# A change to a kernel

A Trainium2 kernel in raw Bass. Each change is traced through the code before it is run; then its result is given, and at the end why.

## The inputs

From the reference program:

~~~python
D_MODEL = 1024
BATCH = 1
SEQ = 512
DEPTH = 2
N_EVEN = (DEPTH + 1) // 2
N_ODD = DEPTH // 2
D_FF = 2816
RMS_EPS = 1e-6
ROPE_THETA = 10000.0
GLA_HEADS = 4
GLA_DK = 64
GLA_DV = 128
GLA_GATE_RANK = 16
GLA_GATE_TAU = 16.0
GLA_CHUNK = 64
POOL_WINDOWS = (2, 4, 8, 16)
POOL_GROUPS = 4
POOL_GROUP_DIM = 128
POOL_DIM = POOL_GROUPS * POOL_GROUP_DIM
ATT_HEADS = 8
ATT_KV_HEADS = 2
ATT_HEAD_DIM = 128
IDX_HEADS = 4
IDX_DIM = 64
TOPK_MAX = 256
Q_BLOCK = 128
EVEN_SIZES = (GLA_HEADS * GLA_DK, GLA_HEADS * GLA_DK, GLA_HEADS * GLA_DV, GLA_HEADS * GLA_DV, GLA_GATE_RANK, POOL_DIM)
EVEN_IN = sum(EVEN_SIZES)
EVEN_SPLITS = tuple(int(s) for s in np.cumsum(EVEN_SIZES)[:-1])
EVEN_MIX = GLA_HEADS * GLA_DV + POOL_DIM
ODD_SIZES = (ATT_HEADS * ATT_HEAD_DIM, ATT_KV_HEADS * ATT_HEAD_DIM, ATT_KV_HEADS * ATT_HEAD_DIM, IDX_HEADS * IDX_DIM, IDX_DIM, IDX_HEADS)
ODD_IN = sum(ODD_SIZES)
ODD_SPLITS = tuple(int(s) for s in np.cumsum(ODD_SIZES)[:-1])
CHUNK = 64
def setup_inputs(seed=0):
    out = dict(first_inputs(seed))
    for name, value in second_inputs(seed + 1).items():
        if name != "x":
            out[name + "_2"] = value
    return out
def setup_inputs(seed=0):
    import zlib
    import numpy as np
    out = dict(_drawn_inputs(seed))
    spreads = {}
    factors = {'ffn1_norm': 3.213,
     'ffn2_norm': 4.175,
     'gla_out_norm': 14.901,
     'pool_scale': 10.645,
     'final_norm': 2.782,
     'ada_b_2': 3.18,
     'a_norm_w_2': 3.113,
     'b_qn_w_2': 8.0,
     'b_kn_w_2': 8.0}
    for name, (base, spread) in spreads.items():
        noise = np.random.default_rng([zlib.crc32(name.encode()), seed]).standard_normal(out[name].shape)
        drawn = base * np.exp(spread * noise) if base else spread * noise
        out[name] = __import__('jax').numpy.asarray(drawn.astype(out[name].dtype))
    for name, factor in factors.items():
        out[name] = (out[name] * factor).astype(out[name].dtype)
    return out
~~~

## The kernel

This version passes the check below. Parts that the changes do not touch are left out, as marked.

~~~python
from contextlib import ExitStack
import concourse.bass as bass
from concourse import mybir
ALU = mybir.AluOpType
ACT = mybir.ActivationFunctionType
AX = mybir.AxisListType
F32 = mybir.dt.float32
F32R = mybir.dt.float32r
I32 = mybir.dt.int32
P = 128
T = 512
D = 1024
KT = D // P
TT = T // P
FF = 2816
FT = FF // P
# ... lines 17 to 19 left out
ROPE_THETA = 10000.0
# ... lines 21 to 25 left out
POOL_GROUPS = 4
# ... lines 27 to 31 left out
FOX_HEADS, FOX_DH = 16, 64
INV_BLOCK = 16
INV_PART = 64
RAW, SPLIT, BANKS = 4, 4, 4
AHEAD = 3
# ... lines 37 to 47 left out
BASE, _b, _t = {}, 0, 0
for _n, _nb, _nt in STAGES:
    BASE[_n] = (_b, _t)
# ... lines 51 to 55 left out
        first = BASE[f"ffn{f}"][0] + AHEAD
# ... lines 57 to 60 left out
R_FFN1, R_MIX, R_FFN2, R_FINAL, R_NORM2, R_FINAL2 = 0, 16, 32, 48, 56, 72
R_GLAN, R_POOLS, R_GATEB, R_GDNN, R_C, R_QN, R_KN, R_INV128, R_INV64 = 80, 84, 88, 90, 91, 99, 100, 101, 102
R_CONV, R_ADAB = P, 2 * P
class Steps:
    def __init__(self, sem, names, lead=0):
        self.sem, self.names, self.n, self.lead = sem, list(names), len(names), lead
# ... lines 67 to 73 left out
    def after(self, name, turn=0):
# ... lines 75 to 79 left out
def first_and_second_block(nc, a, out):
    with ExitStack() as ctx:
        def sem(name):
            return ctx.enter_context(nc.semaphore(name))
# ... lines 84 to 88 left out
        hres = sb("hres", KT * T)
        x_hi, x_lo = sb("x_hi", KT * T, F32R), sb("x_lo", KT * T, F32R)
# ... lines 91 to 111 left out
        ident, ones, ones64 = sb("ident", P), sb("ones", P), sb("ones64", P)
        swap128, swap64 = sb("swap128", P), sb("swap64", P)
        not_above, in_block, off_block = sb("not_above", P), sb("in_block", P), sb("off_block", P)
        par = sb("par", 3 * P)
        ada_hi = nc.alloc_sbuf_tensor_at("ada_hi", [P, T], F32, offset=cursor[0])
        chunk_T = sb("chunk_T", P)
        gate_w = sb("gate_w", 256, parts=16)
# ... lines 119 to 122 left out
        pool_w = sb("pool_w", POOL_GROUPS * P)
        small = sb("small", 80)
        eps_c, half_pi, nfox_b, dt_b, neg_a, eps2_c, eps_q = (small[:, k:k + 1] for k in range(7))
# ... lines 126 to 131 left out
        stage_rows = [tile(f"stage_rows{k}", 16 + k) for k in range(3)]
        x_in = tile("x_in", 0, 8)
        causal = tile("causal", 20)[:, 0:P]
        bank = [ctx.enter_context(nc.psum_tensor(f"bank{k}", [P, T], F32)) for k in range(8)]
        w_loaded = [sem(f"w_loaded{s}") for s in range(RAW)]
        part_loaded = sem("part_loaded")
        w_hi_done = sem("w_hi_done")
# ... lines 139 to 148 stand in the diff
        mean_done, std_done, rs_done = sem("mean_done"), sem("std_done"), sem("rs_done")
        diag_done, rstd_in_bank, rstd_done = sem("diag_done"), sem("rstd_in_bank"), sem("rstd_done")
        final_in_bank = sem("final_in_bank")
        xn_done, x_hi_done, x_ready = sem("xn_done"), sem("x_hi_done"), sem("x_ready")
# ... lines 153 to 162 left out
        def load_raw(sp, raw, src, i=0, n=0, cols=(0, P), kts=KT):
            sp.wait_ge(w_lo_done, raw + 1 + i * n)
            dst = w_raw[raw % RAW].rearrange("p (k c) -> p k c", c=P)[:, 0:kts, cols[0]:cols[1]]
            sp.dma_start(dst, src).then_inc(w_loaded[raw % RAW], 16)
        def load(sp, b, src, i=0, n=0, cols=(0, P), kts=KT):
            load_raw(sp, raw_of(b), src, i, n, cols, kts)
        def load_parts(sp, b, before, parts):
            raw = raw_of(b)
            sp.wait_ge(w_lo_done, raw + 1)
            for k, (src, (c0, c1)) in enumerate(parts):
                dst = w_raw[raw % RAW].rearrange("p (k c) -> p k c", c=P)[:, :, c0:c1]
                if k < len(parts) - 1:
                    sp.dma_start(dst, src).then_inc(part_loaded, 16)
                    sp.wait_ge(part_loaded, 16 * (before + k + 1))
                else:
                    sp.dma_start(dst, src).then_inc(w_loaded[raw % RAW], 16)
        def loaded(raw, i=0, n=0):
            return w_loaded[raw % RAW], 16 * (raw // RAW + 1) + i * (16 * n // RAW)
        def split_hi(act, b, i=0, n=0, raws=None):
            raw = raw_of(b)
            act.wait_ge(*loaded(raw, i, n if raws is None else raws))
            act.wait_ge(block_done, b + 1 + i * n)
            act.activation(w_hi[b % SPLIT][:], w_raw[raw % RAW][:], ACT.Copy).then_inc(w_hi_done, 1)
        def split_lo(dve, b, i=0, n=0):
            dve.wait_ge(w_hi_done, b + 1 + i * n)
            s = b % SPLIT
            dve.tensor_tensor(w_lo[s][:], w_raw[raw_of(b) % RAW][:], w_hi[s][:].bitcast(F32), ALU.subtract).then_inc(w_lo_done, 1)
        def products(pe, b, out, rhs_hi, rhs_lo, kts, first, last, i=0, n=0, part=None, parts=2, raws=None):
            if not part:
                pe.wait_ge(w_lo_done, RAW + raw_of(b) + 1 + i * (n if raws is None else raws))
            s = b % SPLIT
            for kk, kt in enumerate(kts):
                if part is not None and kk // (KT // parts) != part:
                    continue
                w = slice(kk * P, kk * P + P)
                for m, (lhs, rhs) in enumerate(((w_hi[s], rhs_hi), (w_hi[s], rhs_lo), (w_lo[s], rhs_hi))):
                    mm = pe.matmul(out, lhs[:, w], rhs(kt), start=first and kk == 0 and m == 0,
                                   stop=last and kk == len(kts) - 1 and m == 2)
            if part is None or part == parts - 1:
                mm.then_inc(block_done, 1)
        def x_of(buf):
            return lambda kt: buf[:, kt * T:kt * T + T]
        def weight_cols(w, i, k0=0, k1=KT):
            return w.rearrange("(k p) n -> p k n", p=P)[:, k0:k1, i]
        def in_turns(eng, count, body):
# ... lines 208 to 214 left out
            for u in range(4 * turns, count):
                body(u, 0, 0)
        def project_sp(sp, w, b0, count, col0):
# ... lines 218 to 233 stand in the diff
                    for u in range(4):
                        one(u, i, 4)
                for u in range(count // 4 * 4, count):
                    one(u, 0, 0)
        def first_product(pe, run, b0, t0):
            pe.wait_ge(tile_free, t0 + 1)
            for k in range(KT):
                pe.wait_ge(x_ready, KT * run + k + 1)
                products(pe, b0, bank[t0 % BANKS][:], x_of(x_hi), x_of(x_lo), range(KT), True, True, part=k, parts=KT)
        def project_dve(dve, b0, t0, count, take):
            def one(u, i, n):
                split_lo(dve, b0 + u + AHEAD, i, n)
                dve.wait_ge(block_done, SPLIT + b0 + u + 1 + i * n)
                take(u + i * n, bank[(t0 + u) % BANKS][:]).then_inc(tile_free, 1)
# ... lines 248 to 250 left out
        def down_sp(sp, w, b0, kts):
            parts = cuts(kts)
# ... lines 253 to 265 left out
        def down_pe(pe, b0, t0, kts, hi, lo, h_sem, h_count):
            parts = cuts(kts)
# ... lines 268 to 275 left out
        def down_dve(dve, b0, t0, kts, scale, after=None):
            n = len(cuts(kts))
            for q in range(KT):
# ... lines 279 to 285 left out
                dve.scalar_tensor_tensor(r, bank[(t0 + q) % BANKS][:], s, r, ALU.mult, ALU.add).then_inc(tile_free, 1)
# ... lines 287 to 289 left out
        def square_act(act, r, k, ready, count0):
            act.wait_ge(ready, count0 + k)
            if k == 0:
                if r == W_NORM:
                    act.wait_ge(sw_made, 1)
                if r:
                    act.wait_ge(mean_done, r)
                act.wait_ge(*ada_idle(r))
            if k >= 3:
                act.wait_ge(sum_added, (KT - 2) * r + k - 2)
                if r == W_NORM:
                    act.wait_ge(sum_added_w, k - 2)
            x = hres[:, k * T:k * T + T]
            act.activation((sq[k % 2] if k else sumsq)[:], x, ACT.Square).then_inc(squared, 1)
            if r == W_NORM:
                act.activation((sq_w[k % 2] if k else sumsq_w)[:], x, ACT.Square, scale=sw[:, k:k + 1]).then_inc(squared_w, 1)
        def ada_idle(r):
            return ada_added, 1 + 3 * 4 * ADA_TURNS * (2 if r >= W_NORM else 1 if r >= 4 else 0)
        def sums_pool(pool, r):
            for k in range(1, KT - 1):
                pool.wait_ge(squared, KT * r + k + 1)
                if k > 1:
                    pool.wait_ge(sum_added, (KT - 2) * r + k - 1)
                pool.tensor_tensor(sumsq[:], sumsq[:], sq[k % 2][:], ALU.add).then_inc(sum_added, 1)
                if r == W_NORM:
                    pool.wait_ge(squared_w, k + 1)
                    if k > 1:
                        pool.wait_ge(sum_added_w, k - 1)
                    pool.tensor_tensor(sumsq_w[:], sumsq_w[:], sq_w[k % 2][:], ALU.add).then_inc(sum_added_w, 1)
        def mean_pe(pe, r):
# ... lines 320 to 322 left out
            if r == W_NORM:
                pe.wait_ge(sum_added_w, KT - 2)
                for t in range(TT):
                    pe.matmul(bank[4][:, TT + t:TT + t + 1], sumsq_w[:, t * P:t * P + P], ones[:, 0:1], start=False, stop=False, skip_group_check=True)
            pe.wait_ge(squared, KT * (r + 1))
            for t in range(TT):
                mm = pe.matmul(bank[4][:, t:t + 1], sq[1][:, t * P:t * P + P], ones[:, 0:1], start=False, stop=True, skip_group_check=True)
            if r == W_NORM:
                pe.wait_ge(squared_w, KT)
# ... lines 332 to 339 stand in the diff
                std = act.activation(std4[:, TT:2 * TT], bank[4][:, TT:2 * TT], ACT.Sqrt, bias=eps2_c, scale=1.0 / D)
            std.then_inc(std_done, 1)
        def rs_dve(dve, r):
# ... lines 343 to 359 left out
        def spread_pe(pe, r):
            if r == W_NORM:
                pe.wait_ge(diag_done, spreads(r) - 1)
                pe.matmul(bank[4][:], ones[:], diag[0][:], start=True, stop=True).then_inc(rstd_in_bank, 1)
                pe.wait_ge(diag_done, spreads(r))
                pe.matmul(bank[6][:], ones[:], diag[1][:], start=True, stop=True).then_inc(final_in_bank, 1)
            else:
                pe.wait_ge(diag_done, spreads(r))
                pe.matmul(bank[4][:], ones[:], diag[0][:], start=True, stop=True).then_inc(rstd_in_bank, 1)
        def fold_hi(act, gain, k, ready, count0):
            act.wait_ge(ready, count0 + k)
            x = slice(k * T, k * T + T)
            act.activation(x_hi[:, x], hres[:, x], ACT.Copy, scale=gain[:, k:k + 1]).then_inc(x_hi_done, 1)
# ... lines 373 to 377 left out
        def fold_dve(dve, gain, run, ready, count0):
            def after(k):
                dve.wait_ge(ready, count0 + k)
                dve.wait_ge(x_hi_done, KT * run + k + 1)
                x = slice(k * T, k * T + T)
                dve.scalar_tensor_tensor(x_lo[:, x], hres[:, x], gain[:, k:k + 1], x_hi[:, x].bitcast(F32),
                                         ALU.mult, ALU.subtract).then_inc(x_ready, 1)
            return after
        def weights_act(act):
            act.wait_ge(sw_squared, 1)
            act.activation(sw[:], sw[:], ACT.Sqrt, bias=eps_c).then_inc(sw_made, 1)
# ... lines 389 to 395 left out
        def norm_act(act, r, run, shift):
            std_act(act, r)
            for k in range(KT):
                act.wait_ge(xn_done, KT * (run - FOLDED) + k + 1)
                act.activation(x_hi[:, k * T:k * T + T], xn[k % 2][:], ACT.Identity, bias=shift[:, k:k + 1]).then_inc(x_hi_done, 1)
        def norm_dve(dve, r, run, gain, shift):
            spread_dve(dve, r)
            dve.wait_ge(rstd_in_bank, r + 1)
            def low(k):
                dve.wait_ge(x_hi_done, KT * run + k + 1)
                hi = x_hi[:, k * T:k * T + T].bitcast(F32)
                dve.scalar_tensor_tensor(x_lo[:, k * T:k * T + T], xn[k % 2][:], shift[:, k:k + 1], hi,
                                         ALU.add, ALU.subtract).then_inc(x_ready, 1)
            for k in range(KT):
                if k >= 2:
                    low(k - 2)
                    dve.wait_ge(x_ready, KT * run + k - 1)
# ... lines 413 to 415 left out
            low(KT - 1)
        def final_norm_dve(dve):
            dve.wait_ge(final_in_bank, 1)
            for k in range(KT):
                x = hres[:, k * T:k * T + T]
                dve.scalar_tensor_tensor(x, x, par[:, R_FINAL + k:R_FINAL + k + 1], bank[6][:], ALU.mult, ALU.mult).then_inc(normed, 1)
# ... lines 422 to 434 stand in the diff
                with sp.Fori(0, turns) as i:
                    for u in range(4):
                        own(AHEAD + u, i, 4, 8)
                        load_raw(sp, raw_of(b0 + AHEAD + u) + 1, weight_cols(a["ada_w_2"][m], bass.ds(i * (4 * P) + u * P, P)), i, 8)
            o0 = AHEAD + 4 * turns
            with sp.Fori(0, (2 * FT - o0) // 4) as i:
                for u in range(4):
                    own(o0 + u, i, 4, 4)
            for o in range(o0 + (2 * FT - o0) // 4 * 4, 2 * FT):
                own(o)
            down_sp(sp, wo, b0 + 2 * FT, FT)
# ... lines 446 to 470 left out
        def ada_column(pe, f, u, i=0, turns=0):
# ... lines 472 to 474 left out
            pe.matmul(bank[5][:, bass.ds(i * 4 + (4 * turns + u), 1)], ada_sum[u % 4][:], ones[:, 0:1], start=True, stop=True).then_inc(ada_summed, 1)
        def ada_dve(dve, f):
# ... lines 477 to 479 left out
            dve.tensor_tensor(mod[:, n * m:n * m + n], bank[5][:, 0:n], par[:, R_ADAB + n * m:R_ADAB + n * m + n], ALU.add).then_inc(mod_done, 1)
            dve.wait_ge(mod_done, m + 1)
            s = 3 * KT * m + KT
            dve.scalar_tensor_tensor(gain2[:, m * KT:m * KT + KT], mod[:, s:s + KT], 1.0,
                                     par[:, R_NORM2 + m * KT:R_NORM2 + m * KT + KT], ALU.add, ALU.mult).then_inc(gain_done, 1)
            if m == 0:
                dve.wait_ge(gain_done, 1)
# ... lines 487 to 496 stand in the diff
                        ada_column(pe, f, *column)
                    pe.wait_ge(tile_free, t0 + o + 1 + i * 4)
                    products(pe, b0 + o, bank[(t0 + o) % BANKS][:], x_of(x_hi), x_of(x_lo), range(KT), True, True, i, 4, raws=raws)
                first_product(pe, run, b0, t0)
                mean_pe(pe, r)
                one(1)
                spread_pe(pe, r)
                one(2)
                one(3)
                with pe.Fori(0, ADA_TURNS - 1) as i:
                    for u in range(4):
                        one(4 + u, i, raws=8, column=(u, i))
                for u in range(4):
                    one(4 * ADA_TURNS + u, column=(u, 0, ADA_TURNS - 1))
                with pe.Fori(0, FT // 2 - ADA_TURNS - 1) as i:
                    for u in range(4):
                        one(4 * ADA_TURNS + 4 + u, i)
            down_pe(pe, b0 + 2 * FT, t0 + 2 * FT, FT, h_hi, h_lo, h_ready, FT * f + FT)
# ... lines 515 to 521 left out
        def ffn_act(act, f, r, after):
            b0, t0 = BASE[f"ffn{f}"]
            folded_act(act, r)
            def turn(o0, raws, turn0, i, ada):
                for s in range(2):
                    pair = FT * f + 2 * turn0 + s + 1
                    split_hi(act, b0 + o0 + 2 * s + AHEAD, i, 4, raws)
                    act.wait_ge(tile_free, BANKS + t0 + o0 + 2 * s + 1 + i * 4)
                    act.activation(gate_s[s][:], gate_s[s][:], ACT.Silu).then_inc(silu_done, 1)
                    split_hi(act, b0 + o0 + 2 * s + 1 + AHEAD, i, 4, raws)
                    act.wait_ge(prod_done, pair + i * 2)
# ... lines 533 to 541 stand in the diff
                    o = o0 + 2 * s
                    split_lo(dve, b0 + o + AHEAD, i, 4)
                    if ada:
                        ada_multiply(dve, f, 2 * s, i)
                    dve.wait_ge(block_done, SPLIT + b0 + o + 1 + i * 4)
                    dve.tensor_tensor(gate_s[s][:], bank[(t0 + o) % BANKS][:], rstd[:], ALU.mult).then_inc(tile_free, 1)
                    split_lo(dve, b0 + o + 1 + AHEAD, i, 4)
                    if ada:
                        ada_multiply(dve, f, 2 * s + 1, i)
                    dve.wait_ge(block_done, SPLIT + b0 + o + 2 + i * 4)
                    dve.tensor_tensor(prod[s][:], bank[(t0 + o + 1) % BANKS][:], rstd[:], ALU.mult).then_inc(tile_free, 1)
                    dve.wait_ge(silu_done, pair + i * 2)
                    dve.wait_ge(tile_free, BANKS + t0 + o + 2 + i * 4)
                    dve.tensor_tensor(prod[s][:], prod[s][:], gate_s[s][:], ALU.mult).then_inc(prod_done, 1)
                    dve.wait_ge(h_hi_done, pair + i * 2)
                    h = col(i * 2 + 2 * turn0 + s)
                    dve.tensor_tensor(h_lo[:, h], prod[s][:], h_hi[:, h].bitcast(F32), ALU.subtract).then_inc(h_ready, 1)
            ffn_turns(dve, f, turn)
            if ada_of(f):
                ada_dve(dve, f)
            down_dve(dve, b0 + 2 * FT, t0 + 2 * FT, FT, 0.5, after)
# ... lines 563 to 568 left out
        class Gla:
# ... lines 570 to 598 left out
            pool = Steps(sem("gla_pool"), ["ones", "reset"] + [n for g in (3, 2, 1, 0) for n in gla_windows(g)])
# ... lines 600 to 618 left out
        def gla_pe(pe, run, r):
# ... lines 620 to 663 left out
            def squares_summed(h):
                pe.wait_ge(*G.act.after(f"sq{h}"))
                pe.wait_ge(*(G.act.after(f"ln{h - 2}") if h >= 2 else G.dve.after(f"add1{(6, 5)[h]}")))
                pe.matmul(bank[6 + h % 2][:], ones[:], G.o_sq[h % 2][:], start=True, stop=True).then_inc(*s.done(f"sum{h}"))
            def pooled(g):
                pe.wait_ge(*G.act.after(f"ln{5 - g}" if g >= 2 else f"oc{3 - g}"))
                pe.wait_ge(*G.pool.after(f"less{g}"))
                pe.matmul(gla_pooled(g)[:], pool_w[:, g * P:g * P + P], G.u[g][:], start=True, stop=True).then_inc(*s.done(f"pw{g}"))
# ... lines 672 to 677 left out
            pe.wait_ge(params_loaded, 16 * PARAM_LOADS)
            pe.wait_ge(*gla_taken("a"))
            for m in range(2):
                pe.matmul(bank[4 + m][:], gate_w[:, m * P:m * P + P], G.a_lr[0:16, :], start=True, stop=True).then_inc(*s.done(f"z{m}"))
# ... lines 682 to 720 left out
            def part(q, kts, first, last):
# ... lines 722 to 743 left out
        def gla_act(act, r, after):
# ... lines 745 to 789 left out
            def squares(*heads):
# ... lines 791 to 795 left out
                for h in heads:
                    act.activation(G.o_n[h][:], bank[4 + h % 2][:], ACT.Copy, scale=par[:, R_GLAN + h:R_GLAN + h + 1]).then_inc(*s.done(f"oc{h}"))
            def logarithms(*heads):
                for h in heads:
                    act.wait_ge(*G.pe.after(f"sum{h}"))
                    act.activation(G.o_rs[h][:], bank[6 + h % 2][:], ACT.Ln, bias=eps_c, scale=1.0 / P).then_inc(*s.done(f"ln{h}"))
# ... lines 802 to 824 left out
        def gla_dve(dve, r, after):
# ... lines 826 to 909 left out
            def low(h):
                dve.wait_ge(*G.act.after(f"hi{h}"))
                x = slice(h * T, h * T + T)
                dve.tensor_tensor(h_lo[:, x], G.out(h)[:], h_hi[:, x].bitcast(F32), ALU.subtract).then_inc(*s.done(f"lo{h}"))
# ... lines 914 to 929 left out
        def gla_pool(pool):
# ... lines 931 to 935 left out
            for g in (3, 2, 1, 0):
                pool.wait_ge(*gla_taken(f"u{g}"))
                src = G.u[g]
                for d in range(g + 1):
# ... lines 940 to 943 left out
                    src = dst
# ... lines 945 to 957 left out
        class Dsa:
            b0, t0 = BASE["dsa"]
            kk, wi, qi = tile("dsa_kk", 8), tile("dsa_wi", 9), [tile(f"dsa_qi{m}", 10 + m) for m in range(2)]
# ... lines 961 to 966 left out
            part = [tile(f"dsa_part{m}", (47, 46)[m]) for m in range(2)]
            part2 = [tile(f"dsa_part2{m}", (45, 21)[m]) for m in range(2)]
            straight = [tile(f"dsa_straight{m}", (47, 44)[m]) for m in range(2)]
            turned = [tile(f"dsa_turned{m}", (13, 15)[m]) for m in range(2)]
# ... lines 971 to 1034 left out
        def dsa_pe(pe, run, r):
# ... lines 1036 to 1090 left out
            def turned(u):
                keys = dsa_unit(u)[3]
                pe.wait_ge(*H.pool.after(f"pn{u}"))
                pe.wait_ge(*(H.act.after(f"pc{u - 2}") if u >= 2 else S.act.after(f"sw_{S.late[u - 2]}")))
                for k in range(keys // P):
                    mm = pe.transpose(bank[4 + u % 2][:, k * P:k * P + P], S.p[u % 4][:, k * P:k * P + P], ident[:])
                mm.then_inc(*H.pe.done(f"pt{u}"))
# ... lines 1098 to 1182 left out
        def dsa_dve(dve, r, after):
# ... lines 1184 to 1271 left out
            def low(n):
                t, _, g, _ = dsa_unit(n * DSA_GROUP)
                dve.wait_ge(*H.act.after(f"hi{n}"))
                dve.tensor_tensor(by_heads(h_lo, t, g), heads3(dsa_out(n)), by_heads(h_hi, t, g).bitcast(F32), ALU.subtract).then_inc(*H.dve.done(f"lo{n}"))
# ... lines 1276 to 1314 left out
        class Gdn:
# ... lines 1316 to 1322 left out
            C, inv, tmp = (gdn_blocks[:, k * P:k * P + P].rearrange("p (c i) -> p c i", i=INV_BLOCK) for k in range(3))
# ... lines 1324 to 1401 left out
        def first(h):
            return bank[(4, 7)[h]]
# ... lines 1404 to 1411 left out
        def gdn_sp(sp):
            G, w, wo, b0 = Gdn, a["a_w_in_2"][0], a["a_w_out_2"][0], Gdn.b0
# ... lines 1414 to 1452 left out
        def gdn_pe(pe, run):
# ... lines 1454 to 1470 left out
            def turned(out, x, step):
                for t in range(TT):
                    c = slice(t * P, t * P + P)
                    mm = pe.transpose(out[:, c], x[:, c], ident[:])
                mm.then_inc(*H.pe.done(step))
# ... lines 1476 to 1615 left out
        GDN_CONV = ("q", "k", "v0", "v1")
        def gdn_act(act, after):
# ... lines 1618 to 1707 left out
            def turn(j, p, i, at):
                pe, dve, pool, own = ((lambda n, S=S: act.wait_ge(*S.after(n, j))) for S in (H.pe, H.dve, H.pool, H.act))
                odd, more = 1 - gdn_odd(at), at.kind != "last"
                def run(step, out, src, f, **kw):
# ... lines 1712 to 1801 left out
        def gdn_dve(dve):
# ... lines 1803 to 1807 left out
            dve.scalar_tensor_tensor(G.x[r, :], G.x[r, :], 0.0, G.ax[r, :], ALU.max, ALU.add).then_inc(*s.done("sp"))
# ... lines 1809 to 1816 left out
            def conv(u, j, i, at, odd):
                dve.wait_ge(*at.through(GDN_CONV[u], i))
                dve.wait_ge(*N.act.after(f"cw{u}", j))
                c, src = gdn_conv(u, odd), at.bank(GDN_CONV[u])
                for d, n in ((1, "a"), (2, "b"), (3, None)):
                    if d > 1:
                        dve.wait_ge(*N.dve.after(f"c{'ab'[d - 2]}{u}", j))
                    ins = dve.scalar_tensor_tensor(c[:, d:T], src[:, 0:T - d], par[:, gdn_tap(3 - d, u, j)], c[:, d:T], ALU.mult, ALU.add)
# ... lines 1825 to 1846 left out
            for g in range(4):
                one = [P, 4, P // INV_BLOCK, INV_BLOCK]
                made = dve.tensor_copy(G.pick[g][:, :].rearrange("p (k b c) -> p k b c", k=4, c=INV_BLOCK),
# ... lines 1850 to 1865 left out
            def low(p):
                for h in range(2):
                    dve.wait_ge(*GdnOut.act.after(f"hi_{h}", p))
                    dve.tensor_tensor(G.o_lo[h][:], G.sq[h][:], G.o_hi[h][:].bitcast(F32), ALU.subtract).then_inc(*GdnOut.dve.done(f"lo_{h}"))
            def turn(j, p, i, at):
# ... lines 1871 to 1902 left out
                for k in range(GDN_STEPS):
                    rows = (second(1), second(0), first(0), first(1))[k // 4][:, (k % 4) * P:(k % 4) * P + P].rearrange("p (c i) -> p c i", i=INV_BLOCK)
# ... lines 1905 to 2102 left out
        def fox_next_pe(pe, n, j, m, i):
            F, N = Fox, FoxNext
            k, part = divmod(n, 4)
# ... lines 2106 to 2108 left out
            if n in (7, 10):
                k = (7, 10).index(n)
                pe.wait_ge(*N.act.after(f"sq_{'qk'[k]}", j))
                pe.matmul(fox_bank(m, k)[:], ones64[:], F.sq[k][:], start=True, stop=True).then_inc(*N.pe.done(f"sum_{'qk'[k]}"))
# ... lines 2113 to 2117 left out
        def fox_next_act(act, n, j, m, i, scored):
# ... lines 2119 to 2125 left out
            if n in (8, 11):
# ... lines 2127 to 2129 left out
                act.activation(F.sd[k][:], fox_bank(m, k)[:], ACT.Ln, bias=eps_c, scale=1.0 / FOX_DH).then_inc(*N.act.done(f"ln_{'qk'[k]}"))
# ... lines 2131 to 2150 left out
        def fox_next_dve(dve, n, j, m, i, scored):
# ... lines 2152 to 2155 left out
            def normed(k, x, row):
                n = "qk"[k]
                dve.wait_ge(*N.act.after(f"rs_{n}", j))
                dve.scalar_tensor_tensor(x[:], x[:], par[:, row:row + 1], F.sd[k][:], ALU.mult, ALU.mult).then_inc(*N.dve.done(f"n_{n}"))
# ... lines 2160 to 2189 left out
        def fox_next_pool(pool, j):
            F, N = Fox, FoxNext
            for h in range(2):
                r = fox_rows(h)[0]
                pool.wait_ge(*N.act.after(f"k2_{h}", j))
                pool.tensor_tensor(F.k3[h][r, :], F.k2[h][r, :].bitcast(F32), ones[r, 0:1].to_broadcast([64, T]), ALU.mult).then_inc(*N.pool.done(f"k3_{h}"))
        def fox_pe(pe, run):
# ... lines 2197 to 2200 left out
            def turn(j, i, m, last):
# ... lines 2202 to 2212 left out
                def turned(u):
                    h, b = divmod(u, TT)
                    if b == 0:
                        pe.wait_ge(*H.pool.after(f"pn{u + 3}", j))
                    pe.wait_ge(*(H.act.after(f"pc{u - 2}", j) if u >= 2 else H.act.after(f"ex{u + 6}", j)))
                    for t in range(b, TT):
                        mm = pe.transpose(bank[4 + u % 2][:, (t - b) * P:(t - b + 1) * P], fox_p(TT * h + t)[:, b * P:b * P + P], ident[:])
                    mm.then_inc(*H.pe.done(f"t{u}"))
# ... lines 2221 to 2260 left out
        def fox_act(act, after):
            F, N, H, s = Fox, FoxNext, FoxTurn, Fox.act
            act.sem_inc(H.act.sem, H.act.lead)
            project_act(act, F.b0, 1)
            act.wait_ge(tile_free, BANKS + F.t0 + 1)
            r = slice(0, P)
            act.activation(F.x[r, :], F.f[r, :], ACT.Identity, bias=nfox_b[r, :]).then_inc(*s.done("x"))
            act.activation(F.ax[r, :], F.f[r, :], ACT.Abs, bias=nfox_b[r, :]).then_inc(*s.done("ax"))
# ... lines 2269 to 2273 left out
            for n in range(16):
                if n == 8:
                    act.wait_ge(*F.dve.after("ones"))
# ... lines 2277 to 2301 left out
        def fox_dve(dve, after):
# ... lines 2303 to 2305 left out
            def forget():
# ... lines 2307 to 2309 left out
                dve.wait_ge(*F.pool.after("ones"))
# ... lines 2311 to 2317 left out
                for q in (32, 96):
                    low = dve.tensor_tensor(F.c_parts[q:q + 32, :], F.cum[q:q + 32, :], F.hi48[q:q + 32, :].bitcast(F32), ALU.subtract)
                low.then_inc(*s.done("parts"))
# ... lines 2321 to 2323 left out
                fill.then_inc(*s.done("ones"))
                dve.wait_ge(*s.after("ones"))
            dve.sem_inc(H.dve.sem, 1)
# ... lines 2327 to 2356 left out
        def fox_pool(pool):
            F, H = Fox, FoxTurn
            pool.wait_ge(tile_free, resid("gdn") + KT - 1)
            pool.memset(F.all_ones[:], 1.0).then_inc(*F.pool.done("ones"))
# ... lines 2361 to 2367 left out
            fox_turns(pool, turn)
        ROWS = [("ffn1_norm", R_FFN1), ("mix_norm", R_MIX), ("ffn2_norm", R_FFN2), ("final_norm", R_FINAL),
                ("norm_w_2", R_NORM2), ("final_norm_w_2", R_FINAL2), ("gla_out_norm", R_GLAN), ("pool_scale", R_POOLS),
# ... lines 2371 to 2413 stand in the diff
            def step(ins):
                made[0] += 1
                ins.then_inc(consts_made, 1)
                pool.wait_ge(consts_made, made[0])
            def keep(t, pattern, base, cm, op, fill):
                step(pool.affine_select(out=t, in_=t, pattern=pattern, compare_op=op, fill=fill, base=base, channel_multiplier=cm))
            for k in range(2):
# ... lines 2421 to 2433 stand in the diff
            keep(swap128[:], line, 64, 1, ALU.not_equal, 1.0)
            for b in range(4):
                keep(swap64[:, 32 * b:32 * b + 32], [[-1, 32]], (32 if b % 2 else -32) - 32 * b, 1, ALU.not_equal, 1.0 if b % 2 else -1.0)
            right = [[1, P]]
            keep(not_above[:], right, 0, -1, ALU.is_ge, NEG)
            keep(causal, line, 0, 1, ALU.is_ge, NEG)
# ... lines 2440 to 2448 left out
            step(pool.memset(chunk_T[:], 1.0))
            keep(chunk_T[:], [[1, P]], 0, -1, ALU.is_ge, 0.0)
            step(pool.memset(chunk_T[0:64, 64:P], 0.0))
            for g in range(POOL_GROUPS):
                w = 2 ** (g + 1)
                step(pool.memset(inv_count[:, 16 * g:16 * g + 16], 1.0 / w))
# ... lines 2455 to 2476 stand in the diff
            dve.sem_inc(ada_added, 1)
            dve.sem_inc(ada_summed, 4)
            dve.wait_ge(rows_zeroed, 1)
            dve.memset(eps_c, EPS)
# ... lines 2481 to 2502 stand in the diff
            dve.tensor_reduce(own_block[:], ident[:, :].rearrange("p (g b i) -> p b g i", g=P // INV_PART, i=INV_BLOCK), AX.XY, ALU.add)
            dve.tensor_copy(causal_r[:], causal)
        y_T, y = tile("y_T", 8, KT), tile("y", 30, KT)
        OUT_BANKS = (5, 7, 0, 2, 6, 1, 3, 5)
        def end_sp(sp):
            for b in range(BLOCKS, BLOCKS + AHEAD):
                load(sp, b, weight_cols(a["b_w_out_2"][0], slice(0, P)))
            for t in range(TT):
                for h in range(2):
                    sp.wait_ge(out_taken[h], t + 1)
                    x = slice(h * T, h * T + T)
                    sp.dma_start(out[0, t * P:t * P + P, x], y[:, t * D + h * T:t * D + h * T + T]).then_inc(out_stored, 16)
            sp.wait_ge(out_stored, 2 * 16 * TT)
# ... lines 2516 to 2521 stand in the diff
                square_act(act, r, k, tile_free, resid("fox"))
            return after
        def end_rows(eng, r, h, copy):
# ... lines 2525 to 2546 left out
        def resid(name):
            b0, t0 = BASE[name]
            nt = dict((n, t) for n, _, t in STAGES)[name]
            return BANKS + t0 + nt - KT + 1
        def gain(r):
            return par[:, r:r + KT]
# ... lines 2553 to 2559 stand in the diff
            dsa_sp(sp)
            ffn_sp(sp, 3, a["ffn2_wi"][1], a["ffn2_wo"][1])
            gdn_sp(sp)
# ... lines 2563 to 2584 left out
        def _(act):
            def fold(gain, r, name):
                return fold_act(act, gain, r, tile_free, resid(name))
# ... lines 2588 to 2590 left out
            ffn_act(act, 1, 2, fold(gain(R_FFN1 + KT), 3, "ffn1"))
            ffn_act(act, 2, 3, fold(gain(R_MIX + KT), 4, "ffn2"))
            weights_act(act)
            dsa_act(act, 4, fold(gain(R_FFN2 + KT), 5, "dsa"))
            ffn_act(act, 3, 5, squares_act(act, 6, "ffn3"))
            norm_act(act, 6, 6, mod[:, 0:KT])
# ... lines 2597 to 2611 stand in the diff
            dsa_dve(dve, 4, fold(gain(R_FFN2 + KT), 5, "dsa"))
            ffn_dve(dve, 3, 5, None)
            norm_dve(dve, 6, 6, gain2[:, 2 * KT:3 * KT], mod[:, 0:KT])
            gdn_dve(dve)
            norm_dve(dve, 7, 7, gain2[:, KT:2 * KT], mod[:, 3 * KT:4 * KT])
            fox_dve(dve, None)
            end_dve(dve, 8)
# ... lines 2619 to 2626 stand in the diff
            dsa_pe(pe, 4, 4)
            ffn_pe(pe, 3, 5, 5)
            mean_pe(pe, 6)
            spread_pe(pe, 6)
# ... lines 2631 to 2639 left out
def kernel(**inputs):
# ... lines 2641 to 2646 left out
    for name in _INS:
        v = _np.ascontiguousarray(inputs[name])
        arrays[f"in_{name}_dram"] = v
        args[name] = nc.dram_tensor(f"in_{name}_dram", v.shape, _mybir.dt.from_np(v.dtype), kind="ExternalInput").ap()
    inv = _np.concatenate([_np.float32(ROPE_THETA) ** (-_np.arange(0, d, 2, dtype=_np.float32) / _np.float32(d))
                           for d in (ATT_DH, IDX_DIM, IDX_DIM)]).astype(_np.float32)[None, :]
    arrays["in_inv_dram"] = inv
    args["inv"] = nc.dram_tensor("in_inv_dram", inv.shape, _mybir.dt.float32, kind="ExternalInput").ap()
# ... lines 2655 to 2658 left out
~~~

## The check

Each version is built for the chip and then run in the instruction-level simulator with its race detector on. The run must end, and the outputs must be finite and agree with the reference within bounds. A version can fail by a data race, a semaphore race, a deadlock, NaN or inf, wrong values, a read of memory that it has not written, or a refusal by the build. The simulator fills memory that was never written with NaN and refuses most reads of bytes that still belong to an earlier tile. The race detector takes semaphore waits and drains, with what follows from them, as order. Queue order serves between TensorE's matmuls and transposes, except in the row-tile case below; on another engine it does not order a compute instruction's write after an earlier compute instruction's read, whatever the distance. It also counts as data races, when nothing orders them, two engines on one PSUM bank and 32-partition quadrant, reads included; two matmuls from different row tiles of one tiling mode into one bank and quadrant; and two Pool instructions in which different Q7 cores both read or both write the same 16 partitions, the cores being counted from each operand's start partition. A wait on an engine's compute instruction covers its earlier compute instructions. Most reads of SBUF or PSUM bytes last written under another tensor's name are refused, padding included.

## Change 1, to the kernel above

~~~diff
--- before.py
+++ after.py
@@ -139,10 +139,10 @@
         w_lo_done = sem("w_lo_done")
         block_done = sem("block_done")
         tile_free = sem("tile_free")
-        x_loaded, x_turned, x_taken = sem("x_loaded"), sem("x_turned"), sem("x_taken")
+        x_loaded, x_turned, x_taken = [sem(f"x_loaded{h}") for h in range(2)], sem("x_turned"), sem("x_taken")
         rows_loaded, params_loaded, rows_zeroed = sem("rows_loaded"), sem("params_loaded"), sem("rows_zeroed")
         rows_turned, rows_taken = sem("rows_turned"), sem("rows_taken")
-        consts_made, ident_made = sem("consts_made"), sem("ident_made")
+        consts_made, gain_loaded = sem("consts_made"), sem("gain_loaded")
         eps_made, cond_made = sem("eps_made"), sem("cond_made")
         squared, sum_added = sem("squared"), sem("sum_added")
         squared_w, sum_added_w, sw_made, sw_squared = sem("squared_w"), sem("sum_added_w"), sem("sw_made"), sem("sw_squared")
@@ -218,16 +218,18 @@
             in_turns(sp, count, lambda u, i, n: load(sp, b0 + u, weight_cols(w, bass.ds(col0 + u * P + i * (n * P), P)), i, n))
         def project_act(act, b0, count):
             in_turns(act, count, lambda u, i, n: split_hi(act, b0 + u + AHEAD, i, n))
-        def project_pe(pe, run, b0, t0, count, r=None):
+        def project_pe(pe, run, b0, t0, count, r=None, begun=0):
             def one(u, i, n):
                 pe.wait_ge(tile_free, t0 + u + 1 + i * n)
                 products(pe, b0 + u, bank[(t0 + u) % BANKS][:], x_of(x_hi), x_of(x_lo), range(KT), True, True, i, n)
-            first_product(pe, run, b0, t0)
+            if not begun:
+                first_product(pe, run, b0, t0)
+                begun = 1
             if r is not None:
                 mean_pe(pe, r)
-            for u in range(1, min(count, 4)):
+            for u in range(begun, min(count, 4)):
                 one(u, 0, 0)
-                if u == 1 and r is not None:
+                if u == begun and r is not None:
                     spread_pe(pe, r)
             if count > 4:
                 with pe.Fori(1, count // 4) as i:
@@ -332,8 +334,9 @@
                 for t in range(TT):
                     mm = pe.matmul(bank[4][:, TT + t:TT + t + 1], sq_w[1][:, t * P:t * P + P], ones[:, 0:1], start=False, stop=True, skip_group_check=True)
             mm.then_inc(mean_done, 1)
-        def std_act(act, r):
-            act.activation(small[:, 72 + r % 8:73 + r % 8], eps_c, ACT.Sqrt)
+        def std_act(act, r, warm=True):
+            if warm:
+                act.activation(small[:, 72 + r % 8:73 + r % 8], eps_c, ACT.Sqrt)
             act.wait_ge(mean_done, r + 1)
             std = act.activation(std4[:, 0:TT], bank[4][:, 0:TT], ACT.Sqrt, bias=eps_c, scale=1.0 / D)
             if r == W_NORM:
@@ -422,13 +425,15 @@
         FOLDED = 6
         def ada_of(f):
             return f in ADA_FFNS
-        def ffn_sp(sp, f, wi, wo):
+        def ffn_sp(sp, f, wi, wo, behind=None):
             b0, _ = BASE[f"ffn{f}"]
             def own(o, i=0, n=0, raws=0):
                 src = weight_cols(wi, bass.ds(i * (n // 2 * P) + o // 2 * P + o % 2 * FF, P))
                 load_raw(sp, raw_of(b0 + o), src, i, raws)
             for o in range(AHEAD):
                 own(o)
+                if behind:
+                    behind(o)
             turns = ADA_TURNS if ada_of(f) else 0
             if turns:
                 m = ADA_FFNS.index(f)
@@ -487,10 +492,10 @@
                 dve.tensor_tensor(gain2[:, 2 * KT:3 * KT], gain2[:, 0:KT], par[:, R_FINAL:R_FINAL + KT], ALU.mult).then_inc(gain_done, 1)
                 dve.tensor_tensor(sw[:], par[:, R_FINAL:R_FINAL + KT], par[:, R_FINAL:R_FINAL + KT], ALU.mult).then_inc(sw_squared, 1)
                 dve.wait_ge(gain_done, 2)
-        def ffn_pe(pe, f, run, r):
+        def ffn_pe(pe, f, run, r, begun=0):
             b0, t0 = BASE[f"ffn{f}"]
             if not ada_of(f):
-                project_pe(pe, run, b0, t0, 2 * FT, r)
+                project_pe(pe, run, b0, t0, 2 * FT, r, begun)
             else:
                 def one(o, i=0, turns=0, raws=4, column=None):
                     if column is not None:
@@ -533,9 +538,11 @@
                     act.activation(h_hi[:, col(i * 2 + 2 * turn0 + s)], prod[s][:], ACT.Copy).then_inc(h_hi_done, 1)
             ffn_turns(act, f, turn)
             down_act(act, b0 + 2 * FT, FT, after)
-        def ffn_dve(dve, f, r, after):
+        def ffn_dve(dve, f, r, after, first=None):
             b0, t0 = BASE[f"ffn{f}"]
             folded_dve(dve, r)
+            if first:
+                first(dve)
             def turn(o0, raws, turn0, i, ada):
                 for s in range(2):
                     pair = FT * f + 2 * turn0 + s + 1
@@ -2371,43 +2378,52 @@
                 ("gla_gate_b", R_GATEB), ("a_norm_w_2", R_GDNN), ("c_2", R_C)]
         ROW_LOADS, PARAM_LOADS = len(ROWS) + 2 * 4 + 2, 8
         def start_sp(sp):
+            load_x(sp, 0)
+        def load_x(sp, h):
             for t in range(TT):
-                sp.dma_start(x_in[:, t * D:t * D + D], a["x"][0, t * P:t * P + P, :]).then_inc(x_loaded, 16)
-        def start_act(act):
-            def rows(src):
-                src = src.flatten()
-                return src.rearrange("(r c) -> r c", c=P)
-            act.wait_ge(rows_zeroed, 1)
-            for name, r in ROWS:
+                x = slice(h * D // 2, (h + 1) * D // 2)
+                sp.dma_start(x_in[:, t * D + x.start:t * D + x.stop], a["x"][0, t * P:t * P + P, x]).then_inc(x_loaded[h], 16)
+        def rows(src):
+            src = src.flatten()
+            return src.rearrange("(r c) -> r c", c=P)
+        def start_rows(sp):
+            sp.wait_ge(rows_zeroed, 1)
+            for name, r in ROWS[1:]:
                 src = rows(a[name])
-                act.dma_start(stage_rows[0][r:r + src.shape[0], 0:P], src).then_inc(rows_loaded, 16)
+                sp.dma_start(stage_rows[0][r:r + src.shape[0], 0:P], src).then_inc(rows_loaded, 16)
             for name, r in (("b_qn_w_2", R_QN), ("b_kn_w_2", R_KN)):
                 for half in range(2):
-                    act.dma_start(stage_rows[0][r:r + 1, half * 64:half * 64 + 64], a[name]).then_inc(rows_loaded, 16)
+                    sp.dma_start(stage_rows[0][r:r + 1, half * 64:half * 64 + 64], a[name]).then_inc(rows_loaded, 16)
             for half in range(2):
-                act.dma_start(stage_rows[0][R_INV128:R_INV128 + 1, half * 64:half * 64 + 64], a["inv"][:, 0:64]).then_inc(rows_loaded, 16)
-            act.dma_start(stage_rows[0][R_INV64:R_INV64 + 1, 0:64], a["inv"][:, 64:128]).then_inc(rows_loaded, 16)
-            act.dma_start(stage_rows[0][R_INV64:R_INV64 + 1, 64:128], a["inv"][:, 64:128]).then_inc(rows_loaded, 16)
-            act.dma_start(stage_rows[1][:, 0:P], rows(a["a_conv_w_2"])).then_inc(rows_loaded, 16)
-            act.dma_start(stage_rows[2][0:2 * 3 * KT, 0:P], rows(a["ada_b_2"])).then_inc(rows_loaded, 16)
-            act.dma_start(gate_w[:], a["gla_gate_w"][0]).then_inc(params_loaded, 16)
-            act.dma_start(pool_w[:, :].rearrange("c (g d) -> c g d", g=POOL_GROUPS),
+                sp.dma_start(stage_rows[0][R_INV128:R_INV128 + 1, half * 64:half * 64 + 64], a["inv"][:, 0:64]).then_inc(rows_loaded, 16)
+            sp.dma_start(stage_rows[0][R_INV64:R_INV64 + 1, 0:64], a["inv"][:, 64:128]).then_inc(rows_loaded, 16)
+            sp.dma_start(stage_rows[0][R_INV64:R_INV64 + 1, 64:128], a["inv"][:, 64:128]).then_inc(rows_loaded, 16)
+            sp.dma_start(stage_rows[1][:, 0:P], rows(a["a_conv_w_2"])).then_inc(rows_loaded, 16)
+            sp.dma_start(stage_rows[2][0:2 * 3 * KT, 0:P], rows(a["ada_b_2"])).then_inc(rows_loaded, 16)
+            sp.dma_start(gate_w[:], a["gla_gate_w"][0]).then_inc(params_loaded, 16)
+            sp.dma_start(pool_w[:, :].rearrange("c (g d) -> c g d", g=POOL_GROUPS),
                           a["pool_w"][0].rearrange("g c d -> c g d")).then_inc(params_loaded, 16)
             for r in (0, 32, 64, 96):
-                act.dma_start(nfox_b[r:r + FOX_HEADS, :], a["b_f_bias_2"].rearrange("o h -> h o")).then_inc(params_loaded, 16)
-            act.dma_start(dt_b[32:48, :], a["a_dt_bias_2"].rearrange("o h -> h o")).then_inc(params_loaded, 16)
-            act.dma_start(neg_a[32:48, :], a["a_A_log_2"].rearrange("o h -> h o")).then_inc(params_loaded, 16)
-            split_hi(act, 0)
+                sp.dma_start(nfox_b[r:r + FOX_HEADS, :], a["b_f_bias_2"].rearrange("o h -> h o")).then_inc(params_loaded, 16)
+            sp.dma_start(dt_b[32:48, :], a["a_dt_bias_2"].rearrange("o h -> h o")).then_inc(params_loaded, 16)
+            sp.dma_start(neg_a[32:48, :], a["a_A_log_2"].rearrange("o h -> h o")).then_inc(params_loaded, 16)
+        def start_act(act):
+            name, r = ROWS[0]
+            src = rows(a[name])
+            act.wait_ge(rows_zeroed, 1)
+            act.dma_start(stage_rows[0][r:r + src.shape[0], 0:P], src).then_inc(gain_loaded, 16)
             act.wait_ge(rows_taken, 1)
             for k in range(KT):
                 fold_hi(act, gain(R_FFN1), k, x_taken, 1)
-            for b in range(1, AHEAD):
+                if k < 2:
+                    split_hi(act, k)
+                square_act(act, 0, k, x_taken, 1)
+            for b in range(2, AHEAD):
                 split_hi(act, b)
-            for k in range(KT):
-                square_act(act, 0, k, x_taken, 1)
-            act.wait_ge(eps_made, 1)
+            act.wait_ge(rows_taken, 2)
             act.activation(cond[:], par[:, R_C:R_C + KT], ACT.Silu).then_inc(cond_made, 1)
             act.wait_ge(params_loaded, 16 * PARAM_LOADS)
+            act.wait_ge(eps_made, 1)
         consts_total = []
         def start_pool(pool):
             made = [0]
@@ -2421,13 +2437,16 @@
                 step(pool.memset(stage_rows[2 * k][:, 0:P], 0.0))
             step(pool.memset(small[:], 0.0))
             pool.sem_inc(rows_zeroed, 1)
+            step(pool.memset(ident[:], 0.0))
+            line = [[-1, P]]
+            keep(ident[:], line, 0, 1, ALU.not_equal, 1.0)
+            step(pool.memset(ones[:], 1.0))
+            consts_total.append(made[0])
+            sums_pool(pool, 0)
             step(pool.memset(causal, 0.0))
-            for t, v in ((ident, 0.0), (ones, 1.0), (ones64, 0.0), (swap128, 0.0), (swap64, 0.0), (not_above, 0.0),
+            for t, v in ((ones64, 0.0), (swap128, 0.0), (swap64, 0.0), (not_above, 0.0),
                          (in_block, 1.0), (off_block, 1.0)):
                 step(pool.memset(t[:], v))
-            line = [[-1, P]]
-            keep(ident[:], line, 0, 1, ALU.not_equal, 1.0)
-            pool.sem_inc(ident_made, 1)
             for r in (slice(0, 64), slice(64, P)):
                 step(pool.memset(ones64[r, r], 1.0))
             keep(swap128[:], line, -64, 1, ALU.not_equal, -1.0)
@@ -2455,22 +2474,35 @@
                 for t in range(w - 1):
                     step(pool.memset(inv_count[:, 16 * g + t:16 * g + t + 1], 1.0 / (t + 1)))
             consts_total.append(made[0])
-            sums_pool(pool, 0)
         def start_pe(pe):
             pe.sem_inc(block_done, SPLIT)
-            pe.wait_ge(ident_made, 1)
-            pe.wait_ge(x_loaded, 16 * TT)
-            for k in range(KT):
+            pe.wait_ge(consts_made, consts_total[0])
+            def turned(k):
+                if k % (KT // 2) == 0:
+                    pe.wait_ge(x_loaded[k // (KT // 2)], 16 * TT)
                 if k >= 2:
                     pe.wait_ge(x_taken, k - 1)
                 for t in range(TT):
                     mm = pe.transpose(bank[5 + k % 2][:, t * P:t * P + P], x_in[:, t * D + k * P:t * D + k * P + P], ident[:])
                 mm.then_inc(x_turned, 1)
-                if k == 2:
-                    pe.wait_ge(rows_loaded, 16 * ROW_LOADS)
-                    for n in range(3):
-                        mm = pe.transpose(bank[7][:, n * P:n * P + P], stage_rows[n][:, 0:P], ident[:])
-                    mm.then_inc(rows_turned, 1)
+            pe.wait_ge(gain_loaded, 16)
+            pe.transpose(bank[7][:, 0:2 * KT], stage_rows[0][R_FFN1:R_FFN1 + 2 * KT, 0:P], ident[0:2 * KT, 0:2 * KT]).then_inc(rows_turned, 1)
+            turned(0)
+            turned(1)
+            b0, t0 = BASE["ffn0"]
+            for k in range(KT):
+                if k + 2 < KT:
+                    turned(k + 2)
+                pe.wait_ge(x_ready, k + 1)
+                for u in range(2):
+                    if k == 0:
+                        pe.wait_ge(tile_free, t0 + u + 1)
+                    products(pe, b0 + u, bank[(t0 + u) % BANKS][:], x_of(x_hi), x_of(x_lo), range(KT), True, True, part=k, parts=KT)
+            pe.wait_ge(rows_loaded, 16 * (ROW_LOADS - 1))
+            pe.wait_ge(rows_taken, 1)
+            for n in range(3):
+                mm = pe.transpose(bank[7][:, n * P:n * P + P], stage_rows[n][:, 0:P], ident[:])
+            mm.then_inc(rows_turned, 1)
         def start_dve(dve):
             dve.sem_inc(w_lo_done, RAW)
             dve.sem_inc(tile_free, BANKS)
@@ -2481,22 +2513,25 @@
             dve.memset(eps2_c, EPS * EPS)
             dve.memset(eps_q, EPS * GDN_DH)
             dve.memset(half_pi, TWO_PI / 4).then_inc(eps_made, 1)
-            for k in range(KT):
-                dve.wait_ge(x_turned, k + 1)
-                dve.tensor_copy(hres[:, k * T:k * T + T], bank[5 + k % 2][:]).then_inc(x_taken, 1)
-                if k == 2:
-                    dve.wait_ge(rows_turned, 1)
-                    dve.tensor_copy(par[:], bank[7][:, 0:3 * P]).then_inc(rows_taken, 1)
-            dve.wait_ge(rows_taken, 1)
-            split_lo(dve, 0)
+            dve.wait_ge(consts_made, consts_total[0])
+            dve.wait_ge(rows_turned, 1)
+            dve.tensor_copy(par[:, 0:2 * KT], bank[7][:, 0:2 * KT]).then_inc(rows_taken, 1)
             low = fold_dve(dve, gain(R_FFN1), 0, x_taken, 1)
-            for k in range(KT):
-                low(k)
-            for b in range(1, AHEAD):
+            for k in range(KT + 1):
+                if k < KT:
+                    dve.wait_ge(x_turned, k + 1)
+                    dve.tensor_copy(hres[:, k * T:k * T + T], bank[5 + k % 2][:]).then_inc(x_taken, 1)
+                if k:
+                    low(k - 1)
+                    if k <= 2:
+                        split_lo(dve, k - 1)
+            for b in range(2, AHEAD):
                 split_lo(dve, b)
+            dve.wait_ge(rows_turned, 2)
+            dve.tensor_copy(par[:, 2 * KT:3 * P], bank[7][:, 2 * KT:3 * P]).then_inc(rows_taken, 1)
             dve.wait_ge(cond_made, 1)
         def constants_dve(dve):
-            dve.wait_ge(consts_made, consts_total[0])
+            dve.wait_ge(consts_made, consts_total[1])
             dve.tensor_copy(ident_r[:], ident[:])
             dve.tensor_copy(ones_r[:], ones[:])
             dve.tensor_reduce(eye16[:], ident[:, :].rearrange("p (b i) -> p i b", i=INV_BLOCK), AX.X, ALU.add)
@@ -2516,6 +2551,8 @@
         def end_act(act, r):
             gain = par[:, R_FINAL2:R_FINAL2 + KT]
             def after(k):
+                if k == KT - 1:
+                    act.activation(small[:, 72 + r % 8:73 + r % 8], eps_c, ACT.Sqrt)
                 act.wait_ge(tile_free, resid("fox") + k)
                 x = slice(k * T, k * T + T)
                 act.activation(y_T[:, x], hres[:, x], ACT.Copy, scale=gain[:, k:k + 1]).then_inc(out_normed, 1)
@@ -2553,7 +2590,12 @@
         @block.sync
         def _(sp):
             start_sp(sp)
-            ffn_sp(sp, 0, a["ffn1_wi"][0], a["ffn1_wo"][0])
+            def behind(o):
+                if o == 0:
+                    load_x(sp, 1)
+                if o == AHEAD - 1:
+                    start_rows(sp)
+            ffn_sp(sp, 0, a["ffn1_wi"][0], a["ffn1_wo"][0], behind)
             gla_sp(sp)
             ffn_sp(sp, 1, a["ffn2_wi"][0], a["ffn2_wo"][0])
             ffn_sp(sp, 2, a["ffn1_wi"][1], a["ffn1_wo"][1])
@@ -2597,15 +2639,14 @@
             gdn_act(act, squares_act(act, 7, "gdn"))
             norm_act(act, 7, 7, mod[:, 3 * KT:4 * KT])
             fox_act(act, end_act(act, 8))
-            std_act(act, 8)
+            std_act(act, 8, False)
             end_rows(act, 8, 1, lambda out, x, s: act.activation(out, x, ACT.Copy, scale=s))
         @block.vector
         def _(dve):
             def fold(gain, run, name):
                 return fold_dve(dve, gain, run, tile_free, resid(name))
             start_dve(dve)
-            constants_dve(dve)
-            ffn_dve(dve, 0, 0, fold(gain(R_MIX), 1, "ffn0"))
+            ffn_dve(dve, 0, 0, fold(gain(R_MIX), 1, "ffn0"), constants_dve)
             gla_dve(dve, 1, fold(gain(R_FFN2), 2, "gla"))
             ffn_dve(dve, 1, 2, fold(gain(R_FFN1 + KT), 3, "ffn1"))
             ffn_dve(dve, 2, 3, fold(gain(R_MIX + KT), 4, "ffn2"))
@@ -2619,8 +2660,8 @@
         @block.tensor
         def _(pe):
             start_pe(pe)
-            pe.wait_ge(consts_made, consts_total[0])
-            ffn_pe(pe, 0, 0, 0)
+            ffn_pe(pe, 0, 0, 0, 2)
+            pe.wait_ge(consts_made, consts_total[1])
             gla_pe(pe, 1, 1)
             ffn_pe(pe, 1, 2, 2)
             ffn_pe(pe, 2, 3, 3)
~~~

### Trace

1. Hunks in order.
- Semaphores: `x_loaded` becomes a pair; `ident_made` goes; `gain_loaded` comes.
- `project_pe`: new `begun`, which shifts the first product, the range start and the place of `spread_pe`.
- `std_act`: optional warm-up write of `small[:, 72 + r % 8]`.
- `ffn_sp`: `behind(o)` after each of the first three loads.
- `ffn_pe` and `ffn_dve`: `begun` and `first` passed through.
- Start functions: x comes in two column halves. One gain row load is on ACT, the other row and parameter loads on SP.
- `start_act`: folds, splits and squares interleaved.
- `start_pool`: `ident` and `ones` first, then `sums_pool`, then the other constants; two totals.
- `start_pe`: a 16-row transpose into bank 7, x transposes in banks 5 and 6, products in banks 0 and 1, then the full row transposes.
- `start_dve`: `par[:, 0:16]` early, the rest late.
- `constants_dve` moves behind `folded_dve`; PE waits for `consts_total[1]` before `gla_pe`.
- `end_act`: the Sqrt warm-up moves into `after(7)`.

2. Load counts. Moved row loads: `ROWS[1:]` gives len-1, qn/kn 4, inv 4, conv 1, ada 1, so len+9. `ROW_LOADS - 1` is len+10-1, equal. Parameters: 2 + 4 + 2 = 8 = `PARAM_LOADS`. Each x half has four DMAs, 64 on its own semaphore, and PE waits `16 * TT` = 64 at k=0 and k=4. Columns 0:512 of each row block serve k 0..3, and 512:1024 serve k 4..7. All waits ask for the full total, as the Trainium skill's DMA page requires.

3. Is the early gain read complete? `ffn1_norm` has DEPTH 2 by 1024, hence 16 rows of 128 at rows 0..15; `R_MIX` is 16. ACT loads them after `rows_zeroed`. PE waits `consts_made` at `consts_total[0]`, then `gain_loaded` 16. The transpose takes [16,128] with a [16,16] identity into [128,16] of bank 7. These are fp32 SBUF operands into PSUM, legal. SP concurrently writes only rows from 16 up of `stage_rows[0]`, so nothing overlaps.

4. Bank 7 again: the three late transposes overwrite columns 0:16. DVE read them before `rows_taken` 1, and PE has `pe.wait_ge(rows_taken, 1)`. DVE then waits `rows_turned` 2 and copies only 16:384 into `par`. Every byte of `par` is written once, from a written bank region.

5. The old `dve.wait_ge(rows_taken, 1)` before the gain read on DVE is gone. The Trainium skill's VectorE page says the DRAIN does not make a same-engine read-after-write safe. Is there still an order? `low(0)` waits `x_hi_done` 1, which ACT gives after its own `act.wait_ge(rows_taken, 1)`. The chain closes it. The `hres` read of `low(k-1)` has `x_taken` >= k, which covers the copy of k-1. The late part of `par` reaches DVE through `cond_made`, which ACT increments after `rows_taken` 2.

6. Start loop, by hand.
- PE: turned(0), turned(1). At k=0, turned(2) waits `x_taken` 1, then PE waits `x_ready` 1.
- DVE k=0: copy 0, `x_taken` 1. DVE k=1: copy 1, `x_taken` 2, then low(0) needs `x_hi_done` 1 from fold_hi(0), which needed `x_taken` 1. Then split_lo(0) needs `w_hi_done` 1; ACT's split_hi(0) follows fold_hi(0). `w_lo_done` becomes 5.
- PE product u=0 part 0 waits 4+0+1 = 5 and passes. u=1 part 0 waits 6.
- DVE k=2 needs `x_turned` 3, and turned(2) is already issued; low(1), then split_lo(1), gives 6.
- Middle, PE k=3: turned(5) waits `x_taken` 4, so bank 6 is free of copy 3; `x_ready` 4 comes from low(3) in DVE trip 4, which needs turned(4), issued in PE trip 2.
- Last, PE k=7: no turn; `x_ready` 8 comes from low(7) in DVE trip 8.
No cycle.

7. Two accumulation groups are open together. They are in banks 0 and 1, and the transposes are in 5 and 6. The PSUM page says a `first_mm` clears only its bank × written quadrants. Each group has one start (kk 0, m 0) and one stop (kk 7, m 2). `block_done` goes 4, 5, 6. The next block has u=2, since `range(begun, 4)` starts at 2; the Fori from 1 covers 4 onward. Nothing is repeated or missed.

8. `begun` is ignored if ffn0 is an ada FFN. Is it? `ADA_FFNS` is left out, but `ada_idle` asks for no ada turns for r < 4, one set for r 4 and 5, and two from `W_NORM`. An ada run in ffn0 would have to appear at r=1. With squares r=4 made in ffn2's down part and r=6 in ffn3's, the sets are ffn2 and ffn3. So ffn0 takes `project_pe`.

9. Squares against Pool. ACT square 3 waits `sum_added` 1; Pool's sum 1 needs `squared` 2, already given. Square 7 waits 5; sum 5 needs `squared` 6. Pool's first group waits only on itself. Do the square buffers share bytes with `x_in`, now still live? Their allocation is left out. The squares of later norms run beside the down products, while PE still reads h there, and a persistent `sumsq` cannot lie in h's slots. Nothing printed places it on slots 0..7.

10. Pool's last sum is not waited on by itself before differently based memsets such as `ones64[64:P]`. Before them comes `step(pool.memset(causal, 0.0))` with its wait, and that covers the earlier sum. Closed, also for shifted Q7 cores.

11. Mean and spread of r=0: `ones` and `ident` are in `consts_total[0]`, awaited by PE and DVE. PE mean waits for squares; one(2) needs `w_lo_done` 7, given by split_lo(2) inside `start_dve`. Then `spread_pe` needs the diagonal from `folded_dve`, which needs std from ACT. ACT first needs `rows_taken` 2, params and `eps_made`. The row transposes stand before `mean_pe` and wait for SP's loads and `rows_taken` 1; SP's three `own` waits are 1, 2, 3 against the seed 4, and `rows_zeroed` comes from Pool alone. No cycle. The body of `folded_dve` is partly left out; the visible spread reads `ones` and `diag`.

12. Late constants: `constants_dve` waits `consts_total[1]` and reads `causal` in slot 20, possibly under h. ACT's first h write waits `prod_done`, incremented by DVE after the constants, so the read precedes it. `x_in` and `stage_rows` reads are over before ffn0's DVE turns, through `x_turned` and `rows_turned`. PE waits total[1] before `gla_pe`, and gets DVE-made copies through later `tile_free`. Both totals exist at trace time if Pool's block stands before DVE's and PE's, as the old `consts_total[0]` reads needed too; that block is left out.

13. `small`: SP's parameter DMAs follow `rows_zeroed`; the eps columns are others. ACT's first warm-up comes after `eps_made`. The moved one writes column 72, which is scratch, and `std_act(act, 8, False)` omits the duplicate.

14. Weighing: no race, cycle or unwritten read follows from the printed lines. The riskiest new access is DVE's gain read in `low(0)` right after its own `par` copy, closed by `dve.wait_ge(x_hi_done, KT * run + k + 1)` behind ACT's `rows_taken` wait. The remaining doubt lies in left-out lines: the square buffers' place and other users of changed names. A pass is forecast.

Verdict before the run: it passes the check (chance of passing: 83 in 100).

### Result

The version passed the check. It also gave the right result on a Trainium2 chip.

## Why change 1 passed

A near version failed with a data race:

~~~text
RaceCondition: Single-core race (core 0)
WRITE(stage_rows0_110) without proper synchronization with prior op WRITE(stage_rows0_110) which is Pool instruction #5, but this WRITE is only synchronized with Pool instructions through #4. The current op is SDMA packets on HWDGE queue of SP (qSPDynamicHW) engines 0,1,2,3,4,5,6,7,8,9,10,11,12,13,14,15 (#11 on engine 0).
Prior Instruction I-1660 :  PL Memset out=[dt.float32@stage_rows0_110_set:[[512, 128], [1, 128]]] mode=Const constant=0  update:S[consts_made]++1
[cut]
~~~

From that version to this one:

~~~diff
--- before.py
+++ after.py
@@ -2388,4 +2388,5 @@
             return src.rearrange("(r c) -> r c", c=P)
         def start_rows(sp):
+            sp.wait_ge(rows_zeroed, 1)
             for name, r in ROWS[1:]:
                 src = rows(a[name])
~~~

The easiest place to break was the move of the row loads from ACT to SP. Pool zeroes `stage_rows[0]` and `small`, then gives `pool.sem_inc(rows_zeroed, 1)`. ACT used to wait for that before all these DMAs; now it waits only for its own gain load. SP's earlier waits in this stretch, `sp.wait_ge(w_lo_done, raw + 1 + i * n)` for 1, 2 and 3, are met by DVE's seed of 4, and order nothing after Pool's memset. So `sp.wait_ge(rows_zeroed, 1)` at the head of `start_rows` is the edge. It also covers the later parameter DMAs into `small`.

The near version lacks exactly that line. Its message names the pair: Pool's memset of `stage_rows0` with constant 0, and a write by a DMA on SP's HWDGE queue. It reports SP synchronized with Pool only through instruction 4, while the memset is instruction 5. The deciding rule, from the message and the check, is that two writes of the same bytes by different engines need a semaphore order. Without it a late zero could overwrite loaded rows on a chip (not run).

The other new edges hold as well: the full load counts before the transposes, `rows_taken` 1 before bank 7 is rewritten, and `x_hi_done` before DVE reads the gain.

The trace in hindsight. The forecast was right. Steps 5 and 6 carried it: the gain read closed through `x_hi_done`, and the start loop has no cycle. The decisive edge of the near version was touched only in passing: step 13 says SP's "parameter DMAs follow `rows_zeroed`" and step 11 uses it for deadlock, but no step sets the SP row writes against Pool's memset of `stage_rows[0]`; step 3 checked them only against the gain rows. Step 14 named another access as riskiest. Recounted: moved row loads len(ROWS) + 9, parameters 8, `w_lo_done` 5, 6 and 7. Steps 8, 9, 11 and 12 lean partly on left-out lines: `ADA_FFNS`, the square buffers' place, `folded_dve`, the block order. The pass settles these doubts for the simulator.

To carry over. When DMAs move to another issuing queue, list the waits the old queue gave before them, and check that the new queue is ordered after the engine that zeroed the destination, by its own wait or by a chain through an engine that has waited for it; waits met by a seed that its engine gave before any such wait, like `w_lo_done` here, give no such order.
